# Transformer-style layer: convolution, gated feed-forward, spatial gating, expert routing

A Trainium2 kernel in raw Bass, and a series of changes to it. Each change is traced through the code, then its result is given.

The sync engine streams weight panels into the four slots of `raw`. ScalarE copies each panel into `whi`, VectorE, or GPSIMD in the first stage, subtracts to get the remainder in `wlo`, and TensorE multiplies with both and counts finished panels in `mm_done`. Activations are split in the same way into the two parts of `act`, counted by `act_hi` and `act_lo`. Stages run from a convolution with layer norm through a gated feed-forward, spatial gating with branch fusion, and a router with expert jobs. The engines are ordered only by explicit semaphore counts, most of them linear in the loop index, and `Tally` keeps the counts for an engine's waits on its own results.

## The inputs

The reference program's inputs, by name, type and shape:

~~~text
x: float32 [1, 256, 2048]
meta_tokens: float32 [16, 2048]
rel_bias: float32 [32, 32]
conv_w_in: float32 [1, 2048, 4096]
conv_b_in: float32 [1, 4096]
conv_w_dw: float32 [1, 31, 2048]
conv_b_dw: float32 [1, 2048]
conv_ln_g: float32 [1, 2048]
conv_ln_b: float32 [1, 2048]
conv_w_out: float32 [1, 2048, 2048]
conv_b_out: float32 [1, 2048]
attn_w_qkv: float32 [0, 2048, 2560]
attn_b_qkv: float32 [0, 2560]
attn_sinks: float32 [0, 32]
attn_w_o: float32 [0, 2048, 2048]
attn_b_o: float32 [0, 2048]
norm_mix_pre: float32 [1, 2048]
norm_mix_post: float32 [1, 2048]
norm_ffn_pre: float32 [1, 2048]
norm_ffn_post: float32 [1, 2048]
ffn_w_gate: float32 [1, 2048, 5632]
ffn_w_up: float32 [1, 2048, 5632]
ffn_w_down: float32 [1, 5632, 2048]
norm_mix_g_2: float32 [1, 2048]
w_in_2: float32 [1, 2048, 9216]
conv_w_2: float32 [1, 3, 1024]
sgu_ln_g_2: float32 [1, 1024]
sgu_ln_b_2: float32 [1, 1024]
sgu_w_s_2: float32 [1, 8, 128, 128]
sgu_b_s_2: float32 [1, 8, 128]
w_up_conv_2: float32 [1, 1024, 2048]
w_up_sgu_2: float32 [1, 1024, 2048]
w_out_2: float32 [1, 2048, 2048]
norm_ffn_g_2: float32 [1, 2048]
w_router_group_2: float32 [1, 2048, 4]
b_router_group_2: float32 [1, 4]
w_router_expert_2: float32 [1, 2048, 16]
b_router_expert_2: float32 [1, 16]
w_exp_gate_2: float32 [1, 16, 2048, 512]
w_exp_up_2: float32 [1, 16, 2048, 512]
w_exp_down_2: float32 [1, 16, 512, 2048]
norm_final_g_2: float32 [2048]
~~~

## The kernel

This version passes the check below. Parts that the changes do not touch are left out, as marked.

~~~python
from contextlib import ExitStack, contextmanager
import concourse.bass as bass
from concourse import mybir
ALU = mybir.AluOpType
ACT = mybir.ActivationFunctionType
AX_X = mybir.AxisListType.X
F32 = mybir.dt.float32
F32R = mybir.dt.float32r
BF16 = mybir.dt.bfloat16
I32 = mybir.dt.int32
P = 128
PANEL = 2048
RING = 4
BANK = 512
ds = bass.ds
class Tally:
    def __init__(self, sem):
        self.sem, self.base, self.k = sem, 0, 0
    def mark(self, instruction):
        instruction.then_inc(self.sem, 1)
        self.k += 1
    def wait(self, eng, back=0):
        eng.wait_ge(self.sem, self.base + (self.k - back))
@contextmanager
def rounds(eng, count, *counted):
    before = [t.k for t, _ in counted]
    assert all(isinstance(t.base, int) and t.base == 0 for t, _ in counted)
    with eng.Fori(0, count) as i:
        for t, per in counted:
            t.base = i * per
        yield i
    for (t, per), k in zip(counted, before):
        assert t.k == k + per, (t.k - k, per)
        t.base, t.k = 0, k + per * count
# ... lines 35 to 41 left out
):
    D = x.shape[2]
    T = x.shape[1]
    META = meta_tokens.shape[0]
    TM = META + T
    KT = D // P
    TOK = T // P
    NC = D // BANK
    FF = ffn_w_down.shape[1]
    FT = FF // P
    TAPS = conv_w_dw.shape[1]
    PAD = TAPS - 1 - META
    EXT = PAD + TM
    CW = conv_w_2.shape[2]
    CT = CW // P
    SW = sgu_ln_g_2.shape[1]
    HEADS = sgu_w_s_2.shape[1]
    SBLK = sgu_w_s_2.shape[2]
    HALF = SBLK // 2
    GROUPS = w_router_group_2.shape[2]
    EXPERTS = w_exp_gate_2.shape[1]
    PER = EXPERTS // GROUPS
    DE = w_exp_gate_2.shape[3]
    ET = DE // P
    RMS_EPS, LN_EPS, EPS = 1e-6, 1e-5, 1e-6
    GELU_A = 1.5957691216057308
    GELU_B = GELU_A * 0.044715
    assert T == 2 * P and D == PANEL and SW == HEADS * P and SBLK == P and PAD >= 0 and CW == SW
    A = 0
    B = A + 2 * KT
    C = B + KT
    DN = C + 2 * FT
    ZV = DN + FT
    CH = ZV + 8
    BG = CH + 2 * CT
    U = BG + CT
    GT = U + CT
    UP = GT + 2 * KT
    G = UP + 2 * CT
    MOE = G + KT
    JOB = 3 * PER * ET
    S_B, S_D, S_G = 0, KT, KT + FT
    F_C, F_E = 0, 2 * FT
    F_UP = F_E + (UP - CH)
    F_END = F_UP + 4 * CT
    ctx = ExitStack()
    with ctx:
        arena_at = -(-nc.sbuf_base // 32) * 32
        def sb(name, shape, dt=F32):
            return ctx.enter_context(nc.sbuf_tensor(name, shape, dt))
        def sem(name):
            return ctx.enter_context(nc.semaphore(name))
        BIG = FT * T
        big = sb("big", [P, BIG])
        MR = 2 * KT * P + 2 * D + 2 * P + 2 * P + 2 * ET * P
# ... lines 97 to 117 left out
        ps = ctx.enter_context(nc.psum_tensor("ps", [P, 8, BANK], F32))
# ... lines 119 to 129 left out
        UT = 2 * KT
# ... lines 131 to 151 left out
        V_DW = P
        V_CW2 = 5 * P
        vcol = vT[:, :, :].rearrange("p r c -> p (r c)")
        SSQ, SS, RT, RS, MV, BN, SLOTW = 0, 8, 12, 16, 20, 24, 48
        EPS_AT, LN_EPS_AT = 88, 89
        OHG = TOK * (GROUPS + EXPERTS) + 2 + 2 * 4 * TOK
        GATE = OHG + 4 * 4 * TOK
# ... lines 159 to 257 left out
        def _(sp):
            def panel(n, s, src, rows, first=False):
                slot = s % RING
                if not first:
                    if isinstance(n, int) and n + s - RING < B:
                        sp.wait_ge(lo_pool, n + s - RING + 1)
                    else:
                        sp.wait_ge(lo_ready, n + (s - RING - B + 1))
                dst = raw[:, slot, :].rearrange("p (k c) -> p k c", c=rows)
                sp.dma_start(dst, src).then_inc(raw_in[slot], 16)
            def columns(w, c, width=P):
                return w[:, ds(c, width)].rearrange("(k p) n -> p k n", p=P)
            def rows_of(w, r):
                return w[ds(r, P), :].rearrange("(a p) n -> p a n", p=P)
# ... lines 272 to 323 left out
            def expert_in(w, n, s0, e):
                for q in range(4):
                    src = w[ds(e * D + q * (ET * P), ET * P), :].rearrange("(k p) f -> p k f", p=P)
                    panel(n, s0 + q, src, DE)
            def expert_down(n, s0, e):
                for r in range(ET):
                    panel(n, s0 + r, w_exp_d[ds(e * DE + r * P, P), :].rearrange("(a p) n -> p a n", p=P), D)
            def job(n, e0):
                expert_in(w_exp_g, n, 0, e0)
                expert_in(w_exp_u, n, 4, e0)
                with sp.Fori(0, PER - 1) as e:
                    expert_in(w_exp_g, n + e * 12, 8, e0 + e + 1)
                    expert_in(w_exp_u, n + e * 12, 12, e0 + e + 1)
                    expert_down(n + e * 12, 16, e0 + e)
                expert_down(n, JOB - 4, e0 + (PER - 1))
# ... lines 339 to 350 left out
        def _(pool):
# ... lines 352 to 354 left out
            pool.memset(zrow[:, :], 0.0).then_inc(ones_ready, 1)
            own.wait(pool)
            pool.affine_select(out=ident[:, :], in_=ident[:, :], compare_op=ALU.not_equal, fill=1.0, base=0,
                               pattern=[[-1, P]], channel_multiplier=1).then_inc(ident_ready, 1)
            pool.dma_start(bsB[:, :, :].rearrange("p h i -> p (h i)"),
                           sgu_b_s_2.rearrange("l h i -> l (h i)").to_broadcast([P, HEADS * SBLK])).then_inc(bs_in, 16)
            pool.dma_start(brow[:, 0:GROUPS], b_router_group_2).then_inc(bias_in, 16)
            pool.dma_start(brow[:, GROUPS:GROUPS + EXPERTS], b_router_expert_2).then_inc(bias_in, 16)
            pool.wait_ge(ssq_ready, 3)
            pool.memset(uext[:, :, 0:PAD], 0.0).then_inc(pad_ready, 1)
            with pool.Fori(0, KT // 2) as r:
                n = r * 4
                for s in range(4):
# ... lines 368 to 379 left out
            for t in range(TOK):
                pool.wait_ge(v_norm, t + 1)
                own.mark(pool.tensor_tensor(vbuf[:, t, :], vbuf[:, t, :], gB[:, 0:SW], ALU.mult))
                own.wait(pool)
                pool.tensor_tensor(vbuf[:, t, :], vbuf[:, t, :], gB[:, SW:2 * SW], ALU.add).then_inc(v_ready, 1)
            pool.wait_ge(v_ready, 2)
            pool.dma_start(gB[:, :], norm_ffn_g_2.to_broadcast([P, D])).then_inc(gain_in, 16)
            pool.wait_ge(vm_ready, 4)
            for m in range(CT):
                pool.wait_ge(ut_ready, m + 1 + 2)
                pool.tensor_tensor(tiles[:, UT + m, :], tiles[:, UT + m, :], vmb[:, m * T:(m + 1) * T],
                                   ALU.mult).then_inc(ys_ready, 1)
            pool.wait_ge(xn_ready, 7 + 2)
            pool.dma_start(gB[:, :], norm_final_g_2.rearrange("(a d) -> a d", a=1).to_broadcast([P, D])).then_inc(gain_in, 16)
            pool.wait_ge(spat_done, 1)
            own.mark(pool.memset(wsT[:, 0, :], 1.0))
            own.wait(pool)
            pool.affine_select(out=wsT[:, 0, :], in_=wsT[:, 0, :], compare_op=ALU.is_gt, fill=0.0, base=0,
                               pattern=[[1, P]], channel_multiplier=-1).then_inc(tri_ready, 1)
            pool.wait_ge(mm_done, MOE)
            pool.iota(iota.bitcast(I32), pattern=[[1, P]], base=0, channel_multiplier=0).then_inc(tri_ready, 1)
        @block.scalar
        def _(a):
            own = Tally(act_own)
            fn = nc.scalar.activation
            def hi(n, s, s_slot=None):
                if not (isinstance(n, int) and n + s < 2):
                    a.wait_ge(mm_done, n + (s - 1))
                a.wait_ge(raw_in[s % RING], n * 4 + (16 * (s // RING) + 16))
                fn(whi[:, s % 2, :], raw[:, s % RING, :], ACT.Copy).then_inc(hi_ready, 1)
            def root(src, dst, scale, eps):
                fn(dst, src, ACT.Sqrt, bias=eps, scale=scale).then_inc(root_ready, 1)
# ... lines 412 to 418 left out
            taps = conv_w_dw[0].rearrange("t (k p) -> (t k) p", p=P)
            for q in range(4):
                r = min(P, TAPS * KT - q * P)
                a.dma_start(vst[0:r, 1 + q, :], taps[q * P:q * P + r, :]).then_inc(vec_in, 16)
            a.dma_start(vst[0:3 * CT, 5, :], conv_w_2[0].rearrange("t (k p) -> (t k) p", p=P)).then_inc(vec_in, 16)
            a.dma_start(wst, sgu_w_s_2[0].rearrange("h i j -> i h j")).then_inc(ws_in, 16)
            a.dma_start(wr[:, :, 0:GROUPS], w_router_group_2[0].rearrange("(k p) g -> p k g", p=P)).then_inc(wr_in, 16)
            a.dma_start(wr[:, :, GROUPS:GROUPS + EXPERTS],
                        w_router_expert_2[0].rearrange("(k p) g -> p k g", p=P)).then_inc(wr_in, 16)
            a.wait_ge(var_ready, 3)
            for t in range(TOK):
                a.wait_ge(x_in, 32)
                fn(tiles[:, 8 * t:8 * t + 8, :].rearrange("p k c -> p (k c)"), h[:, t, :], ACT.Square,
                   accum_out=st[:, SS + t:SS + t + 1]).then_inc(ssq_ready, 1)
            a.wait_ge(meta_in, 16)
# ... lines 434 to 438 left out
            hi(0, 1)
            a.wait_ge(vec_ready, 1)
            for k in range(KT):
                a.wait_ge(turned, k + 1)
                fn(xTA[:, k, 0:TM], ps[:, k % 8, 0:TM], ACT.Copy,
                   scale=vcol[:, V_PRE + k:V_PRE + k + 1]).then_inc(xhi_ready, 1)
            with a.Fori(0, KT // 2) as g:
                for s in range(4):
                    m = s // 2
                    if s % 2:
                        a.wait_ge(glu_done, g * 2 + (m + 2 - 1))
                    hi(g * 4, s + 2)
                    if s % 2:
                        fn(sgA[:, m, :], ps[:, 4 + s, 0:TM], ACT.Sigmoid,
                           bias=vcol[:, ds(g * 2 + (V_BIN + KT + m), 1)]).then_inc(sig_a, 1)
            for q in range(4):
                a.wait_ge(cent, q + 1)
                fn(tmp[:, q // 2, (q % 2) * 4 * T:(q % 2 + 1) * 4 * T],
                   cv[:, 4 * q:4 * q + 4, :].rearrange("p k c -> p (k c)"), ACT.Square).then_inc(sq_done, 1)
            a.wait_ge(sums_done, 2)
            root(ps[:, 1, 0:T], rstdb, 1.0 / D, st[:, LN_EPS_AT:LN_EPS_AT + 1])
            def silu_tile(j, s):
                a.wait_ge(z_ready, j + (s + 1))
                a.wait_ge(u_ready, j + (s - 1 + 2))
                fn(sg[:, s % 2, :], xs[:, s % 2, :], ACT.Sigmoid).then_inc(zs_ready, 1)
            def split_act(src, step, s, panel, ready=None):
                if ready is not None:
                    a.wait_ge(ready[0], ready[1])
                if panel is not None:
                    a.wait_ge(mm_done, panel - 1)
                fn(act[:, s % 2, 0, :], src, ACT.Copy).then_inc(act_hi, 1)
            def tile_of(v, j, s):
                if isinstance(j, int):
                    return v[:, j + s, :]
                return v[:, ds(j + s, 1), :].rearrange("p a c -> p (a c)")
            for s in range(4):
                if s < 2:
                    silu_tile(0, s)
                if s >= 2:
                    split_act(xs[:, s % 2, :], S_B, s - 2, B + s - 2, (u_ready, s - 1 + 2))
                    silu_tile(0, s)
            def b_group(j, last=False):
                for s in range(4):
                    hi(j + B, s + 2)
                    if not (last and s >= 2):
                        split_act(xs[:, s % 2, :], S_B, s, None, (u_ready, j + (s + 3 + 2)))
                    if not last:
                        silu_tile(j, s + 4)
            with a.Fori(0, (KT - 4) // 4) as r:
                j = r * 4
                b_group(j)
            b_group(KT - 4, last=True)
            def post(q, last_panel):
                a.wait_ge(mm_done, last_panel)
                for t in range(TOK):
                    for c in range(NC):
                        fn(tmp[:, t, c * BANK:(c + 1) * BANK], ps[:, t * NC + c, :], ACT.Square,
                           accum_out=st[:, SSQ + t * NC + c:SSQ + t * NC + c + 1]).then_inc(ssq_ready, 1)
                for t in range(TOK):
                    a.wait_ge(var_ready, 3 + 2 * q + t + 1)
                    root(st[:, SS + t:SS + t + 1], st[:, RT + t:RT + t + 1], 1.0 / D, st[:, EPS_AT:EPS_AT + 1])
                pre(3 + 10 * q + 8, 8 * (q + 1))
            def pre(ssq_at, added):
                for t in range(TOK):
                    a.wait_ge(add_done, added - 4 * (TOK - 1 - t))
                    fn(tmp[:, t, :], h[:, t, :], ACT.Square, accum_out=st[:, SS + t:SS + t + 1]).then_inc(ssq_ready, 1)
                    a.wait_ge(ssq_ready, ssq_at + t + 1)
                    root(st[:, SS + t:SS + t + 1], st[:, RT + t:RT + t + 1], 1.0 / D, st[:, EPS_AT:EPS_AT + 1])
            def turn(count, gain):
                for k in range(KT):
                    a.wait_ge(turned, KT * count + k + 1)
                    fn(xT5[:, k, 0:T], ps[:, k % 8, 0:T], ACT.Copy,
                       scale=vcol[:, gain + k:gain + k + 1]).then_inc(xhi_ready, 1)
            post(0, C)
            turn(1, V_FPRE)
            def half(f, s, bank):
                a.wait_ge(feat_free, f + (s + 4 - 1))
                fn(t1[:, s % 2, :], ps[:, bank, T:2 * T], ACT.Copy).then_inc(feat_half, 1)
            with a.Fori(0, FT // 2) as g:
                for s in range(4):
                    a.wait_ge(mm_done, g * 4 + (C + s + 1))
                    half(g * 4 + F_C, s, 4 + s)
                    hi(g * 4 + C, s + 2)
                    if s % 2:
                        a.wait_ge(feat_free, g * 4 + (F_C + s + 4))
                        a.wait_ge(hid_ready, g * 2 + (s // 2 + 2 - 1))
                        fn(sg[:, s // 2, :], xs[:, s // 2, :], ACT.Sigmoid).then_inc(sig_c, 1)
            def rows(n0, src, step, count, ready):
                def group(j, last=False):
                    for s in range(4):
                        hi(j + n0, s + 2)
                        if not (last and s >= 2):
                            split_act(tile_of(src, j, s + 2), step, s, None)
                for s in range(2):
                    split_act(src[:, s, :], step, s, n0 + s, ready)
                with a.Fori(0, (count - 4) // 4) as r:
                    j = r * 4
                    group(j)
                return group(count - 4, last=True)
# ... lines 538 to 544 left out
            for b in range(4):
                a.wait_ge(varg, b + 1)
                fn(vscr[:, b * BANK:(b + 1) * BANK], vscr[:, b * BANK:(b + 1) * BANK], ACT.Sigmoid).then_inc(vsig, 1)
            for t in range(TOK):
                a.wait_ge(var_ready, 7 + t + 1)
                fn(st[:, RT + t:RT + t + 1], st[:, MV + 2 * t + 1:MV + 2 * t + 2], ACT.Sqrt, bias=st[:, EPS_AT:EPS_AT + 1]).then_inc(root_ready, 1)
            def halves(n0, f0, count):
                with a.Fori(0, (count) // 4) as r:
                    j = r * 4
                    for s in range(4):
                        a.wait_ge(mm_done, j + (n0 + s + 1))
                        half(j + f0, s, 4 + s)
                        hi(j + n0, s + 2)
            halves(CH, F_E, 2 * CT)
            halves(BG, F_E + BG - CH, CT)
            with a.Fori(0, (CT) // 4) as r:
                j = r * 4
                for s in range(4):
                    f = F_E + U - CH
                    a.wait_ge(mm_done, j + (U + s + 1))
                    half(j + f, s, 4 + s)
                    hi(j + U, s + 2)
                    a.wait_ge(feat_free, j + (f + s + 5))
                    fn(sg[:, s % 2, :], xs[:, s % 2, :], ACT.Square).then_inc(usq, 1)
                    a.wait_ge(uarg, j + (s + 1))
                    fn(sg[:, s % 2, :], sg[:, s % 2, :], ACT.Sigmoid).then_inc(usig, 1)
            a.sem_inc(gate_ready, 2)
            with a.Fori(0, (2 * KT) // 4) as r:
                j = r * 4
                for s in range(4):
                    f = F_E + GT - CH
                    a.wait_ge(mm_done, j + (GT + s + 1))
                    half(j + f, s, 4 + s)
                    a.wait_ge(feat_free, j + (f + s + 5))
                    hi(j + GT, s + 2)
                    fn(tile_of(tiles, j, s), xs[:, s % 2, :], ACT.Sigmoid).then_inc(gate_ready, 1)
            a.wait_ge(mm_done, UP)
            for q in range(4):
                src = yc if q < 2 else tiles[:, UT:UT + CT, :]
                k = (q % 2) * 4
                if q == 2:
                    a.wait_ge(ys_ready, CT)
                fn(xT5[:, 4 * q:4 * q + 4, 0:T], src[:, k:k + 4, :], ACT.Copy).then_inc(pair_hi, 1)
            with a.Fori(0, (2 * CT) // 4) as r:
                j = r * 4
                for s in range(4):
                    a.wait_ge(mm_done, j + (UP + s + 1))
                    for b in range(2):
                        half(j * 2 + F_UP, 2 * s + b, 4 + (2 * s + b) % 4)
                    hi(j + UP, s + 2)
            for s in range(2):
                a.wait_ge(fused_done, 1)
                fn(act[:, s, 0, :], tiles[:, s, :], ACT.Copy).then_inc(act_hi, 1)
            def g_group(j, last=False):
                for s in range(4):
                    if not (last and s >= 2):
                        hi(j + G, s + 2)
                        split_act(tile_of(tiles, j, s + 2), S_G, s, None)
            with a.Fori(0, (KT - 4) // 4) as r:
                j = r * 4
                g_group(j)
            g_group(KT - 4, last=True)
            pre(23, 24)
            for t in range(TOK):
                a.wait_ge(xn_ready, 7 + t + 1)
                fn(tH[:, t, :], tmp[:, t, :], ACT.Copy).then_inc(thi_ready, 1)
            for q in range(8):
                a.wait_ge(tt_turned, q + 1)
                fn(tiles[:, 2 * q:2 * q + 2, :].rearrange("p k c -> p (k c)"), ps[:, q, :], ACT.Copy).then_inc(tt_ready, 1)
            a.wait_ge(r_shift, 1)
            fn(st[:, 64:72], st[:, 56:64], ACT.Exp).then_inc(r_exp, 1)
# ... lines 616 to 619 left out
            with a.Fori(0, jobs) as jb:
# ... lines 621 to 627 left out
                def gate_up(n, s0, turn_at):
                    for q in range(6):
                        hi(n, s0 + q)
                    if turn_at is not None:
                        a.wait_ge(hid_turned, turn_at)
                        fn(hT[:, 0, :, :].rearrange("p k c -> p (k c)"), ps[:, 2, :], ACT.Copy).then_inc(hT_hi, 1)
                    fn(gsl, ps[:, 0, :], ACT.Sigmoid).then_inc(sig_g, 1)
                    hi(n, s0 + 6)
                    hi(n, s0 + 7)
# ... lines 637 to 646 left out
                hi(n, JOB - 1)
                a.wait_ge(mm_done, n + JOB)
                for c in range(NC):
                    fn(yh[:, 0, c * BANK:(c + 1) * BANK], ps[:, 4 + c, :], ACT.Copy).then_inc(y_hi, 1)
# ... lines 651 to 656 left out
        def _(v):
            own = Tally(dve_own)
            V = nc.vector
            def lo(n, s):
                v.wait_ge(hi_ready, n + (s + 1))
                V.tensor_tensor(wlo[:, s % 2, :], raw[:, s % RING, :], whi[:, s % 2, :], ALU.subtract).then_inc(lo_ready, 1)
            def flat(x3):
                return x3.rearrange("p k c -> p (k c)")
            def tile_of(t, j, s):
                if isinstance(j, int):
                    return t[:, j + s, :]
                return t[:, ds(j + s, 1), :].rearrange("p a c -> p (a c)")
            V.memset(st[:, 0:EPS_AT], 0.0).then_inc(var_ready, 1)
            V.memset(st[:, EPS_AT:EPS_AT + 1], RMS_EPS).then_inc(var_ready, 1)
            V.memset(st[:, LN_EPS_AT:LN_EPS_AT + 1], LN_EPS).then_inc(var_ready, 1)
            v.wait_ge(vec_turned, 1)
            V.tensor_copy(flat(vT[:, 0:4, :]), ps[:, 0, :])
            V.tensor_copy(vT[:, 4, 0:TAPS * KT - 3 * P], ps[:, 1, 0:TAPS * KT - 3 * P])
            V.tensor_copy(vT[:, 5, 0:3 * CT], ps[:, 1, P:P + 3 * CT]).then_inc(vec_ready, 1)
            v.wait_ge(ws_turned, 1)
            for b in range(2):
                own.mark(V.tensor_copy(flat(wsT[:, 4 * b:4 * b + 4, :]), ps[:, 2 + b, :]))
            own.wait(v)
            V.memset(wsT[HALF:P, :, 0:HALF], 0.0).then_inc(ws_ready, 1)
            v.wait_ge(root_ready, 1)
            own.mark(V.reciprocal(st[:, RS:RS + 3], st[:, RT:RT + 3]))
            own.wait(v)
            for t in range(TOK):
                V.tensor_scalar(tmp[:, t, :], h[:, t, :], st[:, RS + t:RS + t + 1], None, ALU.mult).then_inc(xn_ready, 1)
            V.tensor_scalar(gB[0:META, :], gB[0:META, :], st[0:META, RS + 2:RS + 3], None, ALU.mult).then_inc(xn_ready, 1)
            for k in range(KT):
                v.wait_ge(xhi_ready, k + 1)
# ... lines 689 to 693 left out
            with rounds(v, KT // 2, (own, 2 * TAPS - 2)) as g:
                for m in range(2):
                    v.wait_ge(sig_a, g * 2 + (m + 1))
                    V.scalar_tensor_tensor(out=uext[:, ds(g * 2 + m, 1), PAD:EXT].rearrange("p a c -> p (a c)"),
                                           in0=ps[:, 4 + 2 * m, 0:TM], scalar=vcol[:, ds(g * 2 + (V_BIN + m), 1)],
                                           in1=sgA[:, m, :], op0=ALU.add, op1=ALU.mult).then_inc(glu_done, 1)
                for tap in range(TAPS):
                    for m in range(2):
# ... lines 702 to 704 left out
                        if tap == 0:
                            v.wait_ge(glu_done, g * 2 + (m + 1 + 2))
                            ins = V.tensor_scalar(dst, src, w, vcol[:, ds(g * 2 + (V_BDW + m), 1)], ALU.mult, ALU.add)
                        else:
                            own.wait(v, 1 if tap < TAPS - 1 or m == 0 else 0)
                            ins = V.scalar_tensor_tensor(out=dst, in0=src, scalar=w, in1=dst, op0=ALU.mult, op1=ALU.add)
                        if tap == TAPS - 1:
# ... lines 712 to 717 left out
            own.mark(V.tensor_scalar(meanb, ps[:, 0, 0:T], 1.0 / D, None, ALU.mult))
            own.wait(v)
            for q in range(4):
                V.tensor_tensor(cv[:, 4 * q:4 * q + 4, :], cv[:, 4 * q:4 * q + 4, :],
                                meanb.rearrange("p (a c) -> p a c", a=1).to_broadcast([P, 4, T]), ALU.subtract).then_inc(cent, 1)
            v.wait_ge(root_ready, 2)
            own.mark(V.reciprocal(rstdb, rstdb))
            own.wait(v)
            v.sem_inc(u_ready, 2)
            def norm_tile(j, s):
                t = xs[:, s % 2, :]
                if not (isinstance(j, int) and j + s < 2):
                    v.wait_ge(act_lo, j + (s - 1))
                own.mark(V.tensor_tensor(t, tile_of(cv, j, s), rstdb, ALU.mult))
                own.wait(v)
                gcol = vcol[:, ds(j + (V_LG + s), 1)]
                bcol = vcol[:, ds(j + (V_LB + s), 1)]
                V.tensor_scalar(t, t, gcol, bcol, ALU.mult, ALU.add).then_inc(z_ready, 1)
            def silu_tile(j, s):
                v.wait_ge(zs_ready, j + (s + 1))
                t = xs[:, s % 2, :]
                V.tensor_tensor(t, t, sg[:, s % 2, :], ALU.mult).then_inc(u_ready, 1)
            def split_act(src, s, count):
                v.wait_ge(act_hi, count)
                V.tensor_tensor(act[:, s % 2, 1, :], src, act[:, s % 2, 0, :], ALU.subtract).then_inc(act_lo, 1)
            for s in range(4):
                if s >= 2:
                    split_act(xs[:, s % 2, :], s, S_B + s - 1)
                norm_tile(0, s)
                silu_tile(0, s)
            def b_group(j, last=False):
                for s in range(4):
                    if not (last and s >= 2):
                        split_act(xs[:, s % 2, :], s, j + (S_B + s + 3))
                    if not last:
                        norm_tile(j, s + 4)
                    lo(j + B, s + 2)
                    if not last:
                        silu_tile(j, s + 4)
            with rounds(v, (KT - 4) // 4, (own, 4)) as r:
                b_group(r * 4)
            b_group(KT - 4, last=True)
            def post(q, gain):
# ... lines 761 to 763 left out
                for t in range(TOK):
                    v.wait_ge(root_ready, 2 + 4 * q + t + 1)
                    own.mark(V.reciprocal(st[:, RS + t:RS + t + 1], st[:, RT + t:RT + t + 1]))
                    own.wait(v)
                    v.wait_ge(gain_in, gain)
                    for c in range(NC):
# ... lines 770 to 774 left out
                pre(3 + 10 * q + 8, 2 + 4 * q + 2)
            def pre(ssq_at, root_at, gain=None):
                for t in range(TOK):
                    v.wait_ge(ssq_ready, ssq_at + t + 1)
                    v.wait_ge(root_ready, root_at + t + 1)
                    own.mark(V.reciprocal(st[:, RS + t:RS + t + 1], st[:, RT + t:RT + t + 1]))
                    own.wait(v)
                    if gain is None:
                        V.tensor_scalar(tmp[:, t, :], h[:, t, :], st[:, RS + t:RS + t + 1], None, ALU.mult).then_inc(xn_ready, 1)
                    else:
                        v.wait_ge(gain_in, gain)
                        V.scalar_tensor_tensor(out=tmp[:, t, :], in0=h[:, t, :], scalar=st[:, RS + t:RS + t + 1],
                                               in1=gB[:, :], op0=ALU.mult, op1=ALU.mult).then_inc(xn_ready, 1)
            def turn(count, gain):
                for k in range(KT):
                    v.wait_ge(xhi_ready, KT * count + k + 1)
                    V.scalar_tensor_tensor(out=xT5[:, k, T:2 * T], in0=ps[:, k % 8, 0:T],
                                           scalar=vcol[:, gain + k:gain + k + 1], in1=xT5[:, k, 0:T],
                                           op0=ALU.mult, op1=ALU.subtract).then_inc(xlo_ready, 1)
# ... lines 794 to 796 left out
            turn(1, V_FPRE)
            def joined(f, s, bank, dst):
                v.wait_ge(feat_half, f + (s + 1))
                V.tensor_tensor(dst, ps[:, bank, 0:T], t1[:, s % 2, :], ALU.add).then_inc(feat_free, 1)
            with rounds(v, FT // 2, (own, 2)) as g:
                for s in range(4):
                    if s % 2:
                        v.wait_ge(hid_ready, g * 2 + (s // 2 + 2))
                    joined(g * 4 + F_C, s, 4 + s, xs[:, 2 if s % 2 else s // 2, :])
                    lo(g * 4 + C, s + 2)
                    if s % 2:
                        v.wait_ge(sig_c, g * 2 + (s // 2 + 1))
                        own.mark(V.tensor_tensor(sg[:, s // 2, :], sg[:, s // 2, :], xs[:, s // 2, :], ALU.mult))
                        own.wait(v)
                        v.wait_ge(feat_free, g * 4 + (F_C + s + 5))
                        V.tensor_tensor(tile_of(tiles, g * 2, s // 2), sg[:, s // 2, :], xs[:, 2, :], ALU.mult).then_inc(hid_ready, 1)
            def rows(n0, src, step, count):
                def group(j, last=False):
                    for s in range(4):
                        if not (last and s >= 2):
                            split_act(tile_of(src, j, s + 2), s, j + (step + s + 3))
                        lo(j + n0, s + 2)
# ... lines 819 to 829 left out
            for b in range(4):
                v.wait_ge(vsq, b + 1)
                t = vscr[:, b * BANK:(b + 1) * BANK]
                own.mark(V.tensor_scalar(t, t, GELU_B, GELU_A, ALU.mult, ALU.add))
                own.wait(v)
                V.tensor_tensor(t, t, ps[:, b, :], ALU.mult).then_inc(varg, 1)
            for b in range(4):
# ... lines 837 to 839 left out
            for t in range(TOK):
                v.wait_ge(v_free, 2 * t + 2)
                for c in range(2):
                    own.mark(V.bn_stats(st[:, BN + 12 * t + 6 * c:BN + 12 * t + 6 * c + 6], vbuf[:, t, c * BANK:(c + 1) * BANK]))
                own.wait(v)
                V.bn_aggr(st[:, MV + 2 * t:MV + 2 * t + 2], st[:, BN + 12 * t:BN + 12 * t + 12].rearrange("p (a c) -> p a c", a=2)).then_inc(var_ready, 1)
                v.wait_ge(root_ready, 10 + t + 1)
                own.mark(V.reciprocal(st[:, RS + t:RS + t + 1], st[:, RT + t:RT + t + 1]))
                own.wait(v)
                V.tensor_scalar(vbuf[:, t, :], vbuf[:, t, :], st[:, MV + 2 * t:MV + 2 * t + 1],
                                st[:, RS + t:RS + t + 1], ALU.subtract, ALU.mult).then_inc(v_norm, 1)
            own.mark(V.memset(pext[:, :, 0:2], 0.0))
            own.wait(v)
            with rounds(v, CT // 2, (own, 8)) as g:
                for s in range(4):
# ... lines 855 to 857 left out
                    if s % 2:
                        v.wait_ge(feat_free, g * 4 + (F_E + s + 5))
                        own.mark(V.tensor_tensor(pext[:, m, 2:T + 2], xs[:, m, :], xs[:, 2, :], ALU.mult))
                        own.wait(v)
                        y = tile_of(yc, g * 2, m)
                        def w(tap):
                            return vcol[:, ds(g * 2 + (V_CW2 + tap * CT + m), 1)]
                        own.mark(V.tensor_scalar(y, pext[:, m, 0:T], w(0), None, ALU.mult))
                        for tap in (1, 2):
                            own.wait(v)
                            own.mark(V.scalar_tensor_tensor(out=y, in0=pext[:, m, tap:tap + T], scalar=w(tap), in1=y,
                                                            op0=ALU.mult, op1=ALU.add))
            own.wait(v)
            with rounds(v, CT // 4, (own, 4)) as r:
                for s in range(4):
                    f = F_E + BG - CH
                    own.wait(v, 1)
                    joined(r * 4 + f, s, 4 + s, xs[:, s % 2, :])
                    lo(r * 4 + BG, s + 2)
                    v.wait_ge(feat_free, r * 4 + (f + s + 5))
                    y = tile_of(yc, r * 4, s)
                    own.mark(V.tensor_tensor(y, y, xs[:, s % 2, :], ALU.mult))
            v.wait_ge(spat_done, 1)
            v.wait_ge(bs_in, 16)
            for b in range(4):
                V.tensor_tensor(vmb[:, b * BANK:(b + 1) * BANK].rearrange("p (h n i) -> p h n i", h=2, n=TOK),
                                ps[:, b, :].rearrange("p (h n i) -> p h n i", h=2, n=TOK),
                                bsB[:, 2 * b:2 * b + 2, :].rearrange("p h (a i) -> p h a i", a=1).to_broadcast([P, 2, TOK, P]),
                                ALU.add).then_inc(vm_ready, 1)
            v.sem_inc(ut_ready, 2)
            own.wait(v)
            with rounds(v, CT // 4, (own, 4)) as r:
                for s in range(4):
                    f = F_E + U - CH
                    v.wait_ge(ut_ready, r * 4 + (s - 1 + 2))
                    joined(r * 4 + f, s, 4 + s, xs[:, s % 2, :])
                    lo(r * 4 + U, s + 2)
                    v.wait_ge(usq, r * 4 + (s + 1))
                    t = sg[:, s % 2, :]
                    own.mark(V.tensor_scalar(t, t, GELU_B, GELU_A, ALU.mult, ALU.add))
                    own.wait(v)
                    V.tensor_tensor(t, t, xs[:, s % 2, :], ALU.mult).then_inc(uarg, 1)
                    v.wait_ge(usig, r * 4 + (s + 1))
                    V.tensor_tensor(tile_of(tiles, r * 4 + UT, s), t, xs[:, s % 2, :], ALU.mult).then_inc(ut_ready, 1)
            v.wait_ge(ut_ready, CT + 2)
            with v.Fori(0, (2 * KT) // 4) as r:
                j = r * 4
                for s in range(4):
                    f = F_E + GT - CH
                    v.wait_ge(gate_ready, j + (s - 1 + 2))
                    joined(j + f, s, 4 + s, xs[:, s % 2, :])
                    lo(j + GT, s + 2)
            own.wait(v)
            for q in range(4):
                src = yc if q < 2 else tiles[:, UT:UT + CT, :]
# ... lines 913 to 916 left out
            v.wait_ge(gate_ready, 2 * KT + 2)
            with rounds(v, CT // 2, (own, 16 - 4)) as r:
                for s in range(4):
                    for b in range(2):
                        i = 2 * s + b
                        m, br = 2 * (s // 2) + b, s % 2
                        own.wait(v)
                        joined(r * 8 + F_UP, i, 4 + i % 4, xs[:, b, :])
                        v.wait_ge(feat_free, r * 8 + (F_UP + i + 5))
                        gate = tile_of(tiles, r * 4 + br * KT, m)
                        own.mark(V.tensor_tensor(gate, gate, xs[:, b, :], ALU.mult))
                        if br:
                            own.wait(v)
                            own.mark(V.tensor_tensor(tile_of(tiles, r * 4, m), tile_of(tiles, r * 4, m), gate, ALU.add))
                    lo(r * 4 + UP, s + 2)
            own.wait(v)
            v.sem_inc(fused_done, 1)
            def g_rows():
                def group(j, last=False):
                    for s in range(4):
                        if not (last and s >= 2):
                            split_act(tile_of(tiles, j, s + 2), s, j + (S_G + s + 3))
                            lo(j + G, s + 2)
# ... lines 940 to 945 left out
            g_rows()
            v.wait_ge(mm_done, MOE)
            for t in range(TOK):
                for c in range(NC):
# ... lines 950 to 955 left out
            R = wk[:, 0:512]
            at = [0]
            def cols(n, shape=None):
                r = R[:, at[0]:at[0] + n]
                at[0] += n
                return r
            def step(ins):
                own.mark(ins)
                own.wait(v)
            NL = GROUPS + EXPERTS
            lg = cols(TOK * NL).rearrange("p (t c) -> p t c", t=TOK)
# ... lines 967 to 987 left out
            def bc(x2, n):
                return x2.rearrange("p (t a) -> p t a", a=1).to_broadcast([P, TOK, n])
# ... lines 990 to 992 left out
            def first_max(oh, d):
                step(V.tensor_scalar(eq, d, 0.0, None, ALU.is_equal))
                step(V.tensor_tensor(eq, eq, pri, ALU.mult))
                step(V.reduce_max(mx, eq, AX_X))
                step(V.tensor_tensor(oh, eq, bc(mx, 4), ALU.is_equal))
            v.wait_ge(logits_done, 1)
            step(V.tensor_copy(lg, ps[:, 0, 0:2 * 32].rearrange("p (t c) -> p t c", t=2)[:, :, 0:NL]))
            step(V.reduce_max(mx, lg[:, :, 0:GROUPS], AX_X))
            V.tensor_tensor(dg, lg[:, :, 0:GROUPS], bc(mx, 4), ALU.subtract).then_inc(r_shift, 1)
            v.wait_ge(r_shift, 1)
            first_max(ohg, dg)
# ... lines 1004 to 1048 left out
            with v.Fori(0, jobs) as jb:
                n = jb * JOB + MOE
                for t in range(TOK):
                    V.tensor_scalar(Sel[:, t, :], iota, slot[:, t, ds(jb, 1)], None, ALU.is_equal).then_inc(sel_ready, 1)
                for q in range(4):
                    v.wait_ge(gath_lo, jb * 4 + (q + 1))
                    V.tensor_copy(flat(xg[:, 1, 4 * q:4 * q + 4, :]), ps[:, (0, 1, 3, 2)[q], :]).then_inc(xg_lo, 1)
                def turned_lo(count):
                    v.wait_ge(hT_hi, count)
                    V.tensor_tensor(flat(hT[:, 1, :, :]), ps[:, 2, :], flat(hT[:, 0, :, :]), ALU.subtract).then_inc(hT_lo, 1)
                def gate_up(n, s0, count, turn_at):
                    for q in range(6):
                        lo(n, s0 + q)
                    if turn_at is not None:
                        turned_lo(turn_at)
                    v.wait_ge(sig_g, count)
                    V.tensor_tensor(gsl, gsl, ps[:, 0, :], ALU.mult).then_inc(gsl_ready, 1)
                    lo(n, s0 + 6)
                    lo(n, s0 + 7)
                def hidden(n, last, e, count):
                    v.wait_ge(mm_done, n + last)
                    v.wait_ge(gsl_ready, count)
                    V.scalar_tensor_tensor(out=hid, in0=ps[:, 1, :], scalar=st[:, ds(e, 1)],
                                           in1=gsl, op0=ALU.mult, op1=ALU.mult).then_inc(hid_e, 1)
# ... lines 1073 to 1104 left out
        def _(pe):
# ... lines 1106 to 1129 left out
            def sums(first, count, bank, src):
                for k in range(count):
                    i = mm(ps[:, bank, 0:T], ones[:, :], src(first, k), start=False, stop=True, skip_group_check=True)
                return i
            def open_bank(bank, width=BANK):
                return mm(ps[:, bank, 0:width], zrow[:, 0:P], zrow[:, 0:width], start=True, stop=True)
# ... lines 1136 to 1153 left out
            def conv_sums(g, at):
                pe.wait_ge(conv_done, g * 2 + (at + 2))
                for m in range(2):
                    src = cv[:, ds(g * 2 + (at + m), 1), :].rearrange("p a c -> p (a c)")
                    i = mm(ps[:, 0, 0:T], ones[:, :], src, start=False, stop=True, skip_group_check=True)
                return i
# ... lines 1160 to 1181 left out
                def all_banks(part, w):
                    for t in range(TOK):
                        for c in range(NC):
                            i = mm(ps[:, t * NC + c, :], act[:, s % 2, part, t * P:(t + 1) * P],
                                   w[:, s % 2, c * BANK:(c + 1) * BANK], start=False, stop=True, skip_group_check=True)
                    return i
# ... lines 1188 to 1192 left out
            def row_stage(n0, step, count):
                with pe.Fori(0, (count) // 4) as r:
                    j = r * 4
                    for s in range(4):
                        row_panel(j + n0, s, j + (step + s + 1))
            row_stage(B, S_B, KT)
            def turn(count):
                for k in range(KT):
                    if k == 0:
                        pe.wait_ge(xn_ready, 3 + 2 * count)
                    if k >= 8:
                        pe.wait_ge(xlo_ready, KT * count + k - 7)
                    for t in range(TOK):
                        i = tr(ps[:, k % 8, t * P:(t + 1) * P], tmp[:, t, k * P:(k + 1) * P], ident[:, :])
                    i.then_inc(turned, 1)
                pe.wait_ge(xlo_ready, KT * (count + 1))
# ... lines 1209 to 1222 left out
            def feature_stage(n0, f0, count):
                with pe.Fori(0, (count) // 4) as r:
                    j = r * 4
                    for s in range(4):
                        feature_panel(j + n0, s, j + (f0 + s + 1), 4 + s).then_inc(mm_done, 1)
# ... lines 1228 to 1237 left out
                def banks(o, w):
                    for t in range(TOK):
                        for c in range(2):
                            for k in range(2):
                                i = mm(ps[:, 2 * t + c, :], xT5[:, 2 * q + k, o * T + t * P:o * T + (t + 1) * P],
                                       w[:, q % 2, k * SW + c * BANK:k * SW + (c + 1) * BANK],
                                       start=False, stop=True, skip_group_check=True)
                    return i
# ... lines 1246 to 1283 left out
            NL = GROUPS + EXPERTS
# ... lines 1285 to 1343 left out
                        def banks(o, w):
                            for c in range(NC):
                                i = mm(ps[:, 4 + c, :], hT[:, o, r, :], w[:, s % 2, c * BANK:(c + 1) * BANK],
                                       start=False, stop=True, skip_group_check=True)
                            return i
# ... lines 1349 to 1353 left out
                def turn_hidden(count):
                    pe.wait_ge(hid_e, count)
                    for k in range(ET):
                        i = tr(ps[:, 2, k * P:(k + 1) * P], hid[:, k * P:(k + 1) * P], ident[:, :])
                    i.then_inc(hid_turned, 1)
# ... lines 1359 to 1376 left out
_INS = ['x', 'meta_tokens', 'conv_w_in', 'conv_b_in', 'conv_w_dw', 'conv_b_dw', 'conv_ln_g', 'conv_ln_b',
# ... lines 1378 to 1382 left out
def kernel(**inputs):
# ... lines 1384 to 1388 left out
    for name in _INS:
        a = np.ascontiguousarray(inputs[name])
        arrays[f"in_{name}"] = a
        args.append(nc.dram_tensor(f"in_{name}", a.shape, mybir.dt.from_np(a.dtype), kind="ExternalInput").ap())
    o = nc.dram_tensor("out", inputs["x"].shape, F32, kind="ExternalOutput").ap()
# ... lines 1394 to 1397 left out
~~~

## The check

Each version is built for the chip and then run in the instruction-level simulator with its race detector on. The run must end, and the outputs must be finite and agree with the reference within bounds. A version can fail by a data race (a PSUM bank conflict among them), a semaphore race, a deadlock, NaN or inf, wrong values, a read of memory that it has not written, or a refusal by the build. The simulator fills memory that was never written with NaN and refuses most reads of bytes that still belong to an earlier tile.

## Change 1, to the kernel above

~~~diff
--- before.py
+++ after.py
@@ -460,7 +460,7 @@
             def silu_tile(j, s):
                 a.wait_ge(z_ready, j + (s + 1))
                 a.wait_ge(u_ready, j + (s - 1 + 2))
-                fn(sg[:, s % 2, :], xs[:, s % 2, :], ACT.Sigmoid).then_inc(zs_ready, 1)
+                fn(sg[:, s % 2, :], cv[:, ds(j + s, 1), :].rearrange("p a c -> p (a c)"), ACT.Sigmoid).then_inc(zs_ready, 1)
             def split_act(src, step, s, panel, ready=None):
                 if ready is not None:
                     a.wait_ge(ready[0], ready[1])
@@ -481,7 +481,7 @@
                 for s in range(4):
                     hi(j + B, s + 2)
                     if not (last and s >= 2):
-                        split_act(xs[:, s % 2, :], S_B, s, None, (u_ready, j + (s + 3 + 2)))
+                        split_act(tile_of(cv, j, s + 2), S_B, s, j + (B + s + 2), (u_ready, j + (s + 3 + 2)))
                     if not last:
                         silu_tile(j, s + 4)
             with a.Fori(0, (KT - 4) // 4) as r:
@@ -528,7 +528,7 @@
                     for s in range(4):
                         hi(j + n0, s + 2)
                         if not (last and s >= 2):
-                            split_act(tile_of(src, j, s + 2), step, s, None)
+                            split_act(tile_of(src, j, s + 2), step, s, j + (n0 + s + 2))
                 for s in range(2):
                     split_act(src[:, s, :], step, s, n0 + s, ready)
                 with a.Fori(0, (count - 4) // 4) as r:
@@ -735,22 +735,22 @@
                 V.tensor_scalar(t, t, gcol, bcol, ALU.mult, ALU.add).then_inc(z_ready, 1)
             def silu_tile(j, s):
                 v.wait_ge(zs_ready, j + (s + 1))
-                t = xs[:, s % 2, :]
+                t = tile_of(cv, j, s)
                 V.tensor_tensor(t, t, sg[:, s % 2, :], ALU.mult).then_inc(u_ready, 1)
             def split_act(src, s, count):
                 v.wait_ge(act_hi, count)
                 V.tensor_tensor(act[:, s % 2, 1, :], src, act[:, s % 2, 0, :], ALU.subtract).then_inc(act_lo, 1)
             for s in range(4):
-                if s >= 2:
-                    split_act(xs[:, s % 2, :], s, S_B + s - 1)
                 norm_tile(0, s)
                 silu_tile(0, s)
+                if s >= 2:
+                    split_act(cv[:, s - 2, :], s, S_B + s - 1)
             def b_group(j, last=False):
                 for s in range(4):
-                    if not (last and s >= 2):
-                        split_act(xs[:, s % 2, :], s, j + (S_B + s + 3))
                     if not last:
                         norm_tile(j, s + 4)
+                    if not (last and s >= 2):
+                        split_act(tile_of(cv, j, s + 2), s, j + (S_B + s + 3))
                     lo(j + B, s + 2)
                     if not last:
                         silu_tile(j, s + 4)
~~~

The change points both `silu_tile` functions and most of stage B's `split_act` calls at `cv` instead of `xs`, moves the vector engine's `split_act` after `norm_tile`, and passes panel numbers for `mm_done` waits. Two things are to be checked: whether the `act_lo` count that `norm_tile` waits for can be reached in the new order, and whether `cv` holds the normalised tile when `silu_tile` uses it.

`norm_tile` still holds `v.wait_ge(act_lo, j + (s - 1))` for every tile from 2 on, and in the printed lines `act_lo` is raised only by the vector engine's own `split_act`. In the first loop that call now stands after `norm_tile(0, s)` and `silu_tile(0, s)`. Tiles 0 and 1 pass without the wait and leave `act_lo` at 0. At s = 2, `norm_tile` needs 1, and the first `split_act` is two calls behind it in the same stream. VectorE never reaches it. ACT copies tile 0, raises `act_hi` to 1, and then `silu_tile(0, 2)` waits for `z_ready` 3, which only the blocked `norm_tile` can give. TensorE's row panels need `act_lo` too, so nothing outside breaks the circle.

The second place is also at fault. `norm_tile` writes its result to `t = xs[:, s % 2, :]`, while both `silu_tile` functions use `cv`, which holds only the centred values. Those products are wrong, but the outputs are compared only after a run that ends, so the deadlock is met first.

Verdict: it deadlocks.

Result: the version deadlocked.

~~~text
DeadlockException: Deadlock detected!
simulate(): machine quiescent with 45 timeline(s) still parked — deadlock:
  core 0 I-1074: parked on SemWait { wait: SyncWait { sync_type: semaphore, id: 141, ant_name: Some("post_done"), wait_mode: sem_ge_imm, wait_value: Some(8), wait_reg: None }, receive_overhead_ns: 8 }
  core 0 I-1257: parked on SemWait { wait: SyncWait { sync_type: semaphore, id: 135, ant_name: Some("z_ready"), wait_mode: sem_ge_imm, wait_value: Some(3), wait_reg: None }, receive_overhead_ns: 4 }
  core 0 I-3570: parked on SemWait { wait: SyncWait { sync_type: semaphore, id: 140, ant_name: Some("act_lo"), wait_mode: sem_ge_imm, wait_value: Some(1), wait_reg: None }, receive_overhead_ns: 7 }
[cut]
~~~

## Change 2, to the kernel above

~~~diff
--- before.py
+++ after.py
@@ -444,11 +444,10 @@
                    scale=vcol[:, V_PRE + k:V_PRE + k + 1]).then_inc(xhi_ready, 1)
             with a.Fori(0, KT // 2) as g:
                 for s in range(4):
-                    m = s // 2
-                    if s % 2:
-                        a.wait_ge(glu_done, g * 2 + (m + 2 - 1))
                     hi(g * 4, s + 2)
                     if s % 2:
+                        m = s // 2
+                        a.wait_ge(glu_done, g * 2 + (m + 2 - 1))
                         fn(sgA[:, m, :], ps[:, 4 + s, 0:TM], ACT.Sigmoid,
                            bias=vcol[:, ds(g * 2 + (V_BIN + KT + m), 1)]).then_inc(sig_a, 1)
             for q in range(4):
@@ -460,28 +459,25 @@
             def silu_tile(j, s):
                 a.wait_ge(z_ready, j + (s + 1))
                 a.wait_ge(u_ready, j + (s - 1 + 2))
-                fn(sg[:, s % 2, :], xs[:, s % 2, :], ACT.Sigmoid).then_inc(zs_ready, 1)
+                fn(sg[:, s % 2, :], cv[:, ds(j + s, 1), :].rearrange("p a c -> p (a c)"), ACT.Sigmoid).then_inc(zs_ready, 1)
             def split_act(src, step, s, panel, ready=None):
                 if ready is not None:
                     a.wait_ge(ready[0], ready[1])
-                if panel is not None:
-                    a.wait_ge(mm_done, panel - 1)
+                a.wait_ge(mm_done, panel - 1)
                 fn(act[:, s % 2, 0, :], src, ACT.Copy).then_inc(act_hi, 1)
             def tile_of(v, j, s):
                 if isinstance(j, int):
                     return v[:, j + s, :]
                 return v[:, ds(j + s, 1), :].rearrange("p a c -> p (a c)")
             for s in range(4):
-                if s < 2:
-                    silu_tile(0, s)
+                silu_tile(0, s)
                 if s >= 2:
-                    split_act(xs[:, s % 2, :], S_B, s - 2, B + s - 2, (u_ready, s - 1 + 2))
-                    silu_tile(0, s)
+                    split_act(tile_of(cv, 0, s - 2), S_B, s - 2, B + s - 2, (u_ready, s - 1 + 2))
             def b_group(j, last=False):
                 for s in range(4):
                     hi(j + B, s + 2)
                     if not (last and s >= 2):
-                        split_act(xs[:, s % 2, :], S_B, s, None, (u_ready, j + (s + 3 + 2)))
+                        split_act(tile_of(cv, j, s + 2), S_B, s, j + (B + s + 2), (u_ready, j + (s + 3 + 2)))
                     if not last:
                         silu_tile(j, s + 4)
             with a.Fori(0, (KT - 4) // 4) as r:
@@ -528,7 +524,7 @@
                     for s in range(4):
                         hi(j + n0, s + 2)
                         if not (last and s >= 2):
-                            split_act(tile_of(src, j, s + 2), step, s, None)
+                            split_act(tile_of(src, j, s + 2), step, s, j + (n0 + s + 2))
                 for s in range(2):
                     split_act(src[:, s, :], step, s, n0 + s, ready)
                 with a.Fori(0, (count - 4) // 4) as r:
@@ -575,8 +571,8 @@
                     f = F_E + GT - CH
                     a.wait_ge(mm_done, j + (GT + s + 1))
                     half(j + f, s, 4 + s)
+                    hi(j + GT, s + 2)
                     a.wait_ge(feat_free, j + (f + s + 5))
-                    hi(j + GT, s + 2)
                     fn(tile_of(tiles, j, s), xs[:, s % 2, :], ACT.Sigmoid).then_inc(gate_ready, 1)
             a.wait_ge(mm_done, UP)
             for q in range(4):
@@ -599,7 +595,7 @@
                 for s in range(4):
                     if not (last and s >= 2):
                         hi(j + G, s + 2)
-                        split_act(tile_of(tiles, j, s + 2), S_G, s, None)
+                        split_act(tile_of(tiles, j, s + 2), S_G, s, j + (G + s + 2))
             with a.Fori(0, (KT - 4) // 4) as r:
                 j = r * 4
                 g_group(j)
@@ -725,32 +721,30 @@
             own.wait(v)
             v.sem_inc(u_ready, 2)
             def norm_tile(j, s):
-                t = xs[:, s % 2, :]
-                if not (isinstance(j, int) and j + s < 2):
-                    v.wait_ge(act_lo, j + (s - 1))
-                own.mark(V.tensor_tensor(t, tile_of(cv, j, s), rstdb, ALU.mult))
+                t = tile_of(cv, j, s)
+                own.mark(V.tensor_tensor(t, t, rstdb, ALU.mult))
                 own.wait(v)
                 gcol = vcol[:, ds(j + (V_LG + s), 1)]
                 bcol = vcol[:, ds(j + (V_LB + s), 1)]
                 V.tensor_scalar(t, t, gcol, bcol, ALU.mult, ALU.add).then_inc(z_ready, 1)
             def silu_tile(j, s):
                 v.wait_ge(zs_ready, j + (s + 1))
-                t = xs[:, s % 2, :]
+                t = tile_of(cv, j, s)
                 V.tensor_tensor(t, t, sg[:, s % 2, :], ALU.mult).then_inc(u_ready, 1)
             def split_act(src, s, count):
                 v.wait_ge(act_hi, count)
                 V.tensor_tensor(act[:, s % 2, 1, :], src, act[:, s % 2, 0, :], ALU.subtract).then_inc(act_lo, 1)
             for s in range(4):
-                if s >= 2:
-                    split_act(xs[:, s % 2, :], s, S_B + s - 1)
                 norm_tile(0, s)
                 silu_tile(0, s)
+                if s >= 2:
+                    split_act(cv[:, s - 2, :], s, S_B + s - 1)
             def b_group(j, last=False):
                 for s in range(4):
-                    if not (last and s >= 2):
-                        split_act(xs[:, s % 2, :], s, j + (S_B + s + 3))
                     if not last:
                         norm_tile(j, s + 4)
+                    if not (last and s >= 2):
+                        split_act(tile_of(cv, j, s + 2), s, j + (S_B + s + 3))
                     lo(j + B, s + 2)
                     if not last:
                         silu_tile(j, s + 4)
~~~

The change normalises and activates tiles in place in `cv` instead of `xs`, reorders `split_act` and `silu_tile`, gives every scalar-engine `split_act` an `mm_done` wait, and moves two `hi` calls ahead of waits. Two things are to be checked: whether each `cv` tile is final when either engine's `split_act` reads it, and whether the reordered `act_hi`, `act_lo` and `mm_done` waits can all be met.

`norm_tile` scales its `cv` tile in place and raises `z_ready`. ACT's Sigmoid waits for that and raises `zs_ready`, and the product then rewrites the tile and raises `u_ready`, which starts at 2. ACT's `split_act` for tile s - 2 waits for `u_ready` s + 1, the count after products 0 to s - 2. In `b_group`, tile j + s + 2 waits for j + s + 5, the count after its product. The vector `split_act` waits for that Copy's `act_hi`. Every tile has its own place in `cv`, so both engines read final values.

At s = 2, `norm_tile` needs no `act_lo` and gives `z_ready` 3. Product 0 gives the `u_ready` 3 that ACT needs, and Sigmoid, product and Copy follow, making `act_hi` 1. In `b_group` the new `mm_done` threshold, j + B + s + 1, equals that of the `hi` just before it; `rows` and `g_group` match likewise. The moved GT `hi` asks for the count passed at its loop head. The moved `glu_done` wait concerns the tile two back, whose `sig_a` is already raised.

Verdict: it passes the check.

Result: the version passed the check.

## Change 3, on top of change 2

~~~diff
--- before.py
+++ after.py
@@ -358,6 +358,9 @@
                                pattern=[[-1, P]], channel_multiplier=1).then_inc(ident_ready, 1)
             pool.dma_start(bsB[:, :, :].rearrange("p h i -> p (h i)"),
                            sgu_b_s_2.rearrange("l h i -> l (h i)").to_broadcast([P, HEADS * SBLK])).then_inc(bs_in, 16)
+            pool.dma_start(wr[:, :, 0:GROUPS], w_router_group_2[0].rearrange("(k p) g -> p k g", p=P)).then_inc(wr_in, 16)
+            pool.dma_start(wr[:, :, GROUPS:GROUPS + EXPERTS],
+                           w_router_expert_2[0].rearrange("(k p) g -> p k g", p=P)).then_inc(wr_in, 16)
             pool.dma_start(brow[:, 0:GROUPS], b_router_group_2).then_inc(bias_in, 16)
             pool.dma_start(brow[:, GROUPS:GROUPS + EXPERTS], b_router_expert_2).then_inc(bias_in, 16)
             pool.wait_ge(ssq_ready, 3)
@@ -386,7 +389,7 @@
             pool.dma_start(gB[:, :], norm_ffn_g_2.to_broadcast([P, D])).then_inc(gain_in, 16)
             pool.wait_ge(vm_ready, 4)
             for m in range(CT):
-                pool.wait_ge(ut_ready, m + 1 + 2)
+                pool.wait_ge(ut_ready, m + 1)
                 pool.tensor_tensor(tiles[:, UT + m, :], tiles[:, UT + m, :], vmb[:, m * T:(m + 1) * T],
                                    ALU.mult).then_inc(ys_ready, 1)
             pool.wait_ge(xn_ready, 7 + 2)
@@ -422,9 +425,6 @@
                 a.dma_start(vst[0:r, 1 + q, :], taps[q * P:q * P + r, :]).then_inc(vec_in, 16)
             a.dma_start(vst[0:3 * CT, 5, :], conv_w_2[0].rearrange("t (k p) -> (t k) p", p=P)).then_inc(vec_in, 16)
             a.dma_start(wst, sgu_w_s_2[0].rearrange("h i j -> i h j")).then_inc(ws_in, 16)
-            a.dma_start(wr[:, :, 0:GROUPS], w_router_group_2[0].rearrange("(k p) g -> p k g", p=P)).then_inc(wr_in, 16)
-            a.dma_start(wr[:, :, GROUPS:GROUPS + EXPERTS],
-                        w_router_expert_2[0].rearrange("(k p) g -> p k g", p=P)).then_inc(wr_in, 16)
             a.wait_ge(var_ready, 3)
             for t in range(TOK):
                 a.wait_ge(x_in, 32)
@@ -865,7 +865,6 @@
             with rounds(v, CT // 4, (own, 4)) as r:
                 for s in range(4):
                     f = F_E + BG - CH
-                    own.wait(v, 1)
                     joined(r * 4 + f, s, 4 + s, xs[:, s % 2, :])
                     lo(r * 4 + BG, s + 2)
                     v.wait_ge(feat_free, r * 4 + (f + s + 5))
@@ -878,12 +877,9 @@
                                 ps[:, b, :].rearrange("p (h n i) -> p h n i", h=2, n=TOK),
                                 bsB[:, 2 * b:2 * b + 2, :].rearrange("p h (a i) -> p h a i", a=1).to_broadcast([P, 2, TOK, P]),
                                 ALU.add).then_inc(vm_ready, 1)
-            v.sem_inc(ut_ready, 2)
-            own.wait(v)
             with rounds(v, CT // 4, (own, 4)) as r:
                 for s in range(4):
                     f = F_E + U - CH
-                    v.wait_ge(ut_ready, r * 4 + (s - 1 + 2))
                     joined(r * 4 + f, s, 4 + s, xs[:, s % 2, :])
                     lo(r * 4 + U, s + 2)
                     v.wait_ge(usq, r * 4 + (s + 1))
@@ -893,7 +889,6 @@
                     V.tensor_tensor(t, t, xs[:, s % 2, :], ALU.mult).then_inc(uarg, 1)
                     v.wait_ge(usig, r * 4 + (s + 1))
                     V.tensor_tensor(tile_of(tiles, r * 4 + UT, s), t, xs[:, s % 2, :], ALU.mult).then_inc(ut_ready, 1)
-            v.wait_ge(ut_ready, CT + 2)
             with v.Fori(0, (2 * KT) // 4) as r:
                 j = r * 4
                 for s in range(4):
@@ -914,7 +909,6 @@
                     for b in range(2):
                         i = 2 * s + b
                         m, br = 2 * (s // 2) + b, s % 2
-                        own.wait(v)
                         joined(r * 8 + F_UP, i, 4 + i % 4, xs[:, b, :])
                         v.wait_ge(feat_free, r * 8 + (F_UP + i + 5))
                         gate = tile_of(tiles, r * 4 + br * KT, m)
~~~

The change moves the `wr` loads from the scalar to the pool queue, starts `ut_ready` at zero with pool's threshold lowered, and drops several vector-engine waits. Two things are to be checked: whether `joined` overwrites `xs[:, s % 2, :]` only after earlier products have read it, and whether `ut_ready` at `m + 1` means that `tiles[:, UT + m, :]` is written.

In BG, tile s's product reads `xs[:, s % 2, :]`, and `joined` of tile s + 2 overwrites it. Between them `joined` of tile s + 1 is issued and its `feat_free` count is waited for. The Trainium skill's PSUM page gives VectorE a strict FIFO queue, so the product has finished reading. In U, the next tile's `own.wait(v)` separates a product from the overwrite, and its first pass also covers every BG mark. ACT's Square of the old tile is over because of the `usq` wait. Square of the new tile waits for the `feat_free` count of that `joined`, so the product's read of `sg` is over too. At GT's second tile, `joined` needs a `half` that ACT issues after the first tile's `feat_free` count, which comes after the last U product in the queue. In UP, step i + 1's `feat_free` wait stands between product i and the overwrite in step i + 2.

With `v.sem_inc(ut_ready, 2)` gone, only the U products raise `ut_ready`, one each, from 0 to CT = 8. A count of `m + 1` therefore means that products 0 to m are written, and pool's last threshold, 8, is reached. The vector waits with the old offset are removed as well. The `wr` loads have one issuer again, two transfers of 16, so 32 on `wr_in` means that both column ranges have landed.

Verdict: it passes the check.

Result: the version passed the check.

## Change 4, on top of change 3

~~~diff
--- before.py
+++ after.py
@@ -667,8 +667,7 @@
             V.memset(st[:, LN_EPS_AT:LN_EPS_AT + 1], LN_EPS).then_inc(var_ready, 1)
             v.wait_ge(vec_turned, 1)
             V.tensor_copy(flat(vT[:, 0:4, :]), ps[:, 0, :])
-            V.tensor_copy(vT[:, 4, 0:TAPS * KT - 3 * P], ps[:, 1, 0:TAPS * KT - 3 * P])
-            V.tensor_copy(vT[:, 5, 0:3 * CT], ps[:, 1, P:P + 3 * CT]).then_inc(vec_ready, 1)
+            V.tensor_copy(flat(vT[:, 4:6, :]), ps[:, 1, 0:2 * P]).then_inc(vec_ready, 1)
             v.wait_ge(ws_turned, 1)
             for b in range(2):
                 own.mark(V.tensor_copy(flat(wsT[:, 4 * b:4 * b + 4, :]), ps[:, 2 + b, :]))
@@ -794,8 +793,6 @@
                 V.tensor_tensor(dst, ps[:, bank, 0:T], t1[:, s % 2, :], ALU.add).then_inc(feat_free, 1)
             with rounds(v, FT // 2, (own, 2)) as g:
                 for s in range(4):
-                    if s % 2:
-                        v.wait_ge(hid_ready, g * 2 + (s // 2 + 2))
                     joined(g * 4 + F_C, s, 4 + s, xs[:, 2 if s % 2 else s // 2, :])
                     lo(g * 4 + C, s + 2)
                     if s % 2:
@@ -877,9 +874,12 @@
                                 ps[:, b, :].rearrange("p (h n i) -> p h n i", h=2, n=TOK),
                                 bsB[:, 2 * b:2 * b + 2, :].rearrange("p h (a i) -> p h a i", a=1).to_broadcast([P, 2, TOK, P]),
                                 ALU.add).then_inc(vm_ready, 1)
+            v.sem_inc(ut_ready, 2)
+            own.wait(v)
             with rounds(v, CT // 4, (own, 4)) as r:
                 for s in range(4):
                     f = F_E + U - CH
+                    v.wait_ge(ut_ready, r * 4 + (s - 1 + 2))
                     joined(r * 4 + f, s, 4 + s, xs[:, s % 2, :])
                     lo(r * 4 + U, s + 2)
                     v.wait_ge(usq, r * 4 + (s + 1))
~~~

The change merges two copies into `vT` into one of `ps[:, 1, 0:2 * P]`, drops a `hid_ready` wait, and puts back `sem_inc(ut_ready, 2)`, an `own.wait(v)` and the U loop's `ut_ready` wait. Two things are to be checked: whether every copied column of `ps` has been written, and whether pool's `ut_ready` threshold `m + 1` is reached only after `tiles[:, UT + m, :]` is written.

Bank 1 of `ps` receives the turned rows of `vst` slots 4 and 5. Slot 5 is loaded by `a.dma_start(vst[0:3 * CT, 5, :], ...)`. `vmb` holds CT tiles of T = 256 columns in four pieces of 512, so CT is 8 and 24 rows are loaded. Turned, they fill columns P to P + 24, exactly the range that the old second copy took. The merged copy reads `ps[:, 1, 0:2 * P]`, whose last 104 columns have no loaded row behind them. Those words were never written, so the read is refused. On a chip it would move leftover words into `vT` columns beyond `V_CW2 + tap * CT + m`, which ends at 5P + 23, so that part breaks only the check's rule.

With `v.sem_inc(ut_ready, 2)` back, `ut_ready` is 2 plus the number of products, while pool still waits for `m + 1`. At m = 0 and 1 it passes with no product written, and later it runs two tiles early. This second fault would spoil values on a chip, but it lies in the U loop, while the copy belongs to the setup and is reached first.

Verdict: it reads memory that it has not written, or goes out of bounds.

Result: the version read memory that it had not written, or went out of bounds.

~~~text
RuntimeError: Attempt to read data for psum tensor ps (id: 1) accessed memory that's partially uninitialized
~~~
